# A change to a kernel

A Trainium2 kernel in Tile. Each change is traced through the code before it is run; then its result is given, and at the end why.

## The inputs

From the reference program:

~~~python
D_MODEL = 1024
BATCH = 1
SEQ = 256
DEPTH = 2
N_HEADS = 16
HEAD_DIM = D_MODEL // N_HEADS
Q_BLOCK = 128
MOBA_BLOCK = 256
MOBA_TOPK = 3
N_BUCKETS = 32
MAX_DISTANCE = 128
D_FF = 2816
N_EXPERTS = 8
TOP_K = 2
D_FF_EXPERT = 3584
N_DENSE = (DEPTH + 1) // 2
N_MOE = DEPTH // 2
RMS_EPS = 1e-6
NEG_BIG = -1e30
kernel_name = 'hybrid_stickbreak_moba_moe_block'
_drawn_inputs = setup_inputs
def setup_inputs(seed: int = 0) -> dict:
    key = jax.random.key(seed)
    ks = jax.random.split(key, 14)
    nrm = lambda k, shape, fan_in: jax.random.normal(k, shape, jnp.float32) * fan_in ** -0.5
    x = jax.random.normal(ks[0], (BATCH, SEQ, D_MODEL), jnp.float32)
    w_qkv = nrm(ks[1], (DEPTH, D_MODEL, 3 * D_MODEL), D_MODEL)
    w_o = nrm(ks[2], (DEPTH, D_MODEL, D_MODEL), D_MODEL)
    mixer_norm = 1.0 + 0.02 * jax.random.normal(ks[3], (DEPTH, D_MODEL), jnp.float32)
    ffn_norm = 1.0 + 0.02 * jax.random.normal(ks[4], (DEPTH, D_MODEL), jnp.float32)
    rel_bias = 0.5 * jax.random.normal(ks[5], (N_BUCKETS, N_HEADS), jnp.float32)
    w1 = nrm(ks[6], (N_DENSE, D_MODEL, D_FF), D_MODEL)
    w3 = nrm(ks[7], (N_DENSE, D_MODEL, D_FF), D_MODEL)
    w2 = nrm(ks[8], (N_DENSE, D_FF, D_MODEL), D_FF)
    router = nrm(ks[9], (N_MOE, D_MODEL, N_EXPERTS), D_MODEL)
    e_w1 = nrm(ks[10], (N_MOE, N_EXPERTS, D_MODEL, D_FF_EXPERT), D_MODEL)
    e_w3 = nrm(ks[11], (N_MOE, N_EXPERTS, D_MODEL, D_FF_EXPERT), D_MODEL)
    e_w2 = nrm(ks[12], (N_MOE, N_EXPERTS, D_FF_EXPERT, D_MODEL), D_FF_EXPERT)
    final_norm = 1.0 + 0.02 * jax.random.normal(ks[13], (D_MODEL,), jnp.float32)
    return {'x': x, 'w_qkv': w_qkv, 'w_o': w_o, 'mixer_norm': mixer_norm,
            'ffn_norm': ffn_norm, 'rel_bias': rel_bias, 'w1': w1, 'w3': w3, 'w2': w2,
            'router': router, 'e_w1': e_w1, 'e_w3': e_w3, 'e_w2': e_w2,
            'final_norm': final_norm}
def setup_inputs(seed=0):
    import zlib
    import numpy as np
    out = dict(_drawn_inputs(seed))
    spreads = {}
    factors = {}
    for name, (base, spread) in spreads.items():
        noise = np.random.default_rng([zlib.crc32(name.encode()), seed]).standard_normal(out[name].shape)
        drawn = base * np.exp(spread * noise) if base else spread * noise
        out[name] = __import__('jax').numpy.asarray(drawn.astype(out[name].dtype))
    for name, factor in factors.items():
        out[name] = (out[name] * factor).astype(out[name].dtype)
    return out
~~~

## The kernel

This version passes the check below.

~~~python
import math
from contextlib import ExitStack
import concourse.bass as bass
import concourse.tile as tile
from concourse import mybir
from concourse.bass import ds
from concourse._compat import with_exitstack
F32 = mybir.dt.float32
F32R = mybir.dt.float32r
BF16 = mybir.dt.bfloat16
AF = mybir.ActivationFunctionType
ALU = mybir.AluOpType
PSUM = bass.MemoryType.PSUM
P = 128
D = 1024
S = 256
NB = S // P
NC = D // P
NH = 16
DH = 64
DFF = 2816
NE = 8
DFE = 3584
FC = 512
EPS = 1e-6
BIG = 1e30
N_BUCKETS = 32
MAX_DISTANCE = 128
RING = 5
GRAN = 2048
@with_exitstack
def block_kernel(ctx: ExitStack, tc: tile.TileContext, x, w_qkv, w_o, mixer_norm, ffn_norm,
                 rel_bias, w1, w3, w2, router, e_w1, e_w3, e_w2, final_norm, onehot, out):
    nc = tc.nc
    const = ctx.enter_context(tc.tile_pool(name="const", bufs=1))
    ring = ctx.enter_context(tc.tile_pool(name="ring", bufs=RING))
    split = ctx.enter_context(tc.tile_pool(name="split", bufs=3))
    act = ctx.enter_context(tc.tile_pool(name="act", bufs=1))
    gp = ctx.enter_context(tc.tile_pool(name="gp", bufs=2))
    small = ctx.enter_context(tc.tile_pool(name="small", bufs=2))
    psp = ctx.enter_context(tc.tile_pool(name="psp", bufs=1, space=PSUM))
    dramp = ctx.enter_context(tc.tile_pool(name="dramp", bufs=1, space=bass.MemoryType.DRAM))
    bank = [psp.tile([P, FC], F32, name=f"bank{i}") for i in range(8)]
    jobs = []
    def cols(w, f0, fn, nk=4):
        v = w.rearrange("(c p) f -> p c f", p=P)
        for c in range(0, NC, nk):
            jobs.append((v[:, c:c + nk, f0:f0 + fn], nk, fn))
    def rows(w, f0, fn):
        v = w[f0:f0 + fn].rearrange("(p j) d -> p j d", p=P)
        for j in range(0, fn // P, 2):
            jobs.append((v[:, j:j + 2], 2, D))
    def orows(w, r0):
        v = w[r0:r0 + 512].rearrange("(c p) d -> p c d", p=P)
        for j in range(0, 4, 2):
            jobs.append((v[:, j:j + 2], 2, D))
    fcs = [(f, min(FC, DFF - f)) for f in range(0, DFF, FC)]
    ecs = [(f, min(FC, DFE - f)) for f in range(0, DFE, FC)]
    for layer in range(2):
        for g in range(2):
            for part in range(3):
                cols(w_qkv[layer], part * D + g * FC, FC)
        for g in range(2):
            orows(w_o[layer], g * 512)
        if layer == 0:
            for i, (f0, fn) in enumerate(fcs):
                cols(w1[0], f0, fn, 4 if fn == FC else 8)
                cols(w3[0], f0, fn, 4 if fn == FC else 8)
                if i:
                    rows(w2[0], *fcs[i - 1])
            rows(w2[0], *fcs[-1])
    prev = None
    for e in range(NE):
        for f0, fn in ecs:
            cols(e_w1[0, e], f0, fn)
            cols(e_w3[0, e], f0, fn)
            if prev is not None:
                rows(e_w2[0, prev[0]], prev[1], prev[2])
            prev = (e, f0, fn)
    rows(e_w2[0, prev[0]], prev[1], prev[2])
    loaded, n_loaded, n_used = [], [0], [0]
    def load_next():
        i = n_loaded[0]
        if i >= len(jobs):
            return
        src, nk, fn = jobs[i]
        t = ring.tile([P, GRAN], F32, name="raw")
        v = t[:, :nk * fn].rearrange("p (c f) -> p c f", f=fn)
        nc.sync.dma_start(v, src)
        loaded.append((t, nk, fn))
        n_loaded[0] += 1
    def take(n):
        got = []
        while len(got) < n:
            while n_loaded[0] < min(n_used[0] + RING, len(jobs)):
                load_next()
            t, nk, fn = loaded[n_used[0]]
            n_used[0] += 1
            wh = split.tile([P, GRAN], F32R, name="wh")
            wl = split.tile([P, GRAN], F32R, name="wl")
            m = nk * fn
            nc.scalar.activation(wh[:, :m], t[:, :m], AF.Copy)
            nc.vector.tensor_sub(wl[:, :m], t[:, :m], wh[:, :m].bitcast(F32))
            got += [(wh[:, c * fn:(c + 1) * fn], wl[:, c * fn:(c + 1) * fn]) for c in range(nk)]
        assert len(got) == n
        return got
    def mm3(ps, s, m, start, stop):
        nc.tensor.matmul(ps, s[0], m[0], start=start, stop=False)
        nc.tensor.matmul(ps, s[0], m[1], start=False, stop=False)
        nc.tensor.matmul(ps, s[1], m[0], start=False, stop=stop)
    def split_out(src, h, l):
        nc.scalar.activation(h, src, AF.Copy)
        nc.vector.tensor_sub(l, src, h.bitcast(F32))
    ht = [act.tile([P, D], F32, name=f"h{b}") for b in range(NB)]
    for b in range(NB):
        nc.sync.dma_start(ht[b], x[0, b * P:(b + 1) * P])
    def gain(src):
        g = gp.tile([P, D], F32, name="g")
        nc.gpsimd.dma_start(g, src.partition_broadcast(P))
        return g
    g_mix0 = gain(mixer_norm[0])
    ident = const.tile([P, P], F32, name="ident")
    nc.gpsimd.memset(ident, 0.0)
    nc.gpsimd.affine_select(out=ident, in_=ident, compare_op=ALU.not_equal, fill=1.0, base=0,
                            pattern=[[-1, P]], channel_multiplier=1)
    identb = const.tile([P, P], BF16, name="identb")
    nc.vector.tensor_copy(identb, ident)
    maskb = const.tile([P, P], BF16, name="maskb")
    nc.gpsimd.memset(maskb, 0.0)
    nc.gpsimd.affine_select(out=maskb, in_=maskb, compare_op=ALU.is_gt, fill=-BIG, base=0,
                            pattern=[[1, P]], channel_multiplier=-1)
    ones = const.tile([P, P], F32, name="ones")
    nc.gpsimd.memset(ones, 1.0)
    tri = const.tile([P, P], F32, name="tri")
    nc.gpsimd.memset(tri, -1.0)
    nc.gpsimd.affine_select(out=tri, in_=tri, compare_op=ALU.is_ge, fill=0.0, base=0,
                            pattern=[[-1, P]], channel_multiplier=1)
    ntri = const.tile([P, P], F32R, name="ntri")
    nc.vector.tensor_copy(ntri, tri)
    nones = const.tile([P, P], F32R, name="nones")
    nc.vector.tensor_scalar(nones, ones, -1.0, None, op0=ALU.mult)
    stri = const.tile([P, P], F32, name="stri")
    nc.gpsimd.memset(stri, 1.0)
    nc.gpsimd.affine_select(out=stri, in_=stri, compare_op=ALU.is_gt, fill=0.0, base=0,
                            pattern=[[1, P]], channel_multiplier=-1)
    iota = const.tile([P, P], F32, name="iota")
    nc.gpsimd.iota(iota, pattern=[[1, P]], base=0, channel_multiplier=0,
                   allow_small_or_imprecise_dtypes=True)
    before = const.tile([P, NE, NE], F32, name="before")
    nc.gpsimd.memset(before, 1.0)
    nc.gpsimd.affine_select(out=before, in_=before, compare_op=ALU.is_gt, fill=0.0, base=0,
                            pattern=[[1, NE], [-1, NE]], channel_multiplier=0)
    mhalf = const.tile([P, 1], F32, name="mhalf")
    nc.gpsimd.memset(mhalf, -0.5)
    NV = 384
    rb = const.tile([N_BUCKETS, NH], F32, name="rb")
    nc.gpsimd.dma_start(rb, rel_bias)
    oh = const.tile([N_BUCKETS, S], F32, name="oh")
    nc.gpsimd.dma_start(oh, onehot)
    rv_d = dramp.tile([NH, P, NV], F32, name="rv_d")
    def bias_vectors():
        nc.tensor.matmul(bank[7][:NH, :S], rb, oh, start=True, stop=True)
        rv = const.tile([NH, NV], F32, name="rv")
        nc.gpsimd.memset(rv[:, S:], BIG)
        nc.vector.tensor_scalar(rv[:, :S], bank[7][:NH, :S], -1.0, None, op0=ALU.mult)
        nc.gpsimd.dma_start(rv_d, rv.unsqueeze(1).to_broadcast([NH, P, NV]))
    def bias_tile(pool, h0, n):
        t = pool.tile([P, n, S], F32, name="bias")
        src = bass.AP(tensor=rv_d.tensor, offset=rv_d.offset + h0 * P * NV + P - 1,
                      ap=[[NV - 1, P], [P * NV, n], [1, S]])
        nc.gpsimd.dma_start(t, src)
        return t
    hn = [act.tile([P, D], F32, name=f"hn{b}") for b in range(NB)]
    xh = [act.tile([P, NC, P], F32R, name=f"xh{b}") for b in range(NB)]
    xl = [act.tile([P, NC, P], F32R, name=f"xl{b}") for b in range(NB)]
    def norm(b, g, dst):
        ss = small.tile([P, 1], F32, name="ss")
        nc.scalar.activation(dst, ht[b], AF.Square, accum_out=ss)
        ms = small.tile([P, 1], F32, name="ms")
        nc.vector.tensor_scalar(ms, ss, 1.0 / D, EPS, op0=ALU.mult, op1=ALU.add)
        rs = small.tile([P, 1], F32, name="rs")
        nc.gpsimd.tensor_tensor(rs, ms, mhalf, op=ALU.pow)
        nc.vector.scalar_tensor_tensor(dst, ht[b], rs, g, op0=ALU.mult, op1=ALU.mult)
    def norm_t(b, g, banks):
        norm(b, g, hn[b])
        for i in range(2):
            ps = bank[banks[i]]
            for c in range(4):
                nc.tensor.transpose(ps[:, c * P:(c + 1) * P],
                                    hn[b][:, (4 * i + c) * P:(4 * i + c + 1) * P], ident)
            split_out(ps, xh[b][:, 4 * i:4 * i + 4].rearrange("p c t -> p (c t)"),
                      xl[b][:, 4 * i:4 * i + 4].rearrange("p c t -> p (c t)"))
    def xs(b, c):
        return xh[b][:, c], xl[b][:, c]
    def attention(layer, ap, wp, tb):
        oh_t = ap.tile([P, NC, S], F32R, name="oh_t")
        ol_t = ap.tile([P, NC, S], F32R, name="ol_t")
        qs = -0.125 if layer else 0.125
        def project(b, w, ps):
            for c in range(NC):
                mm3(ps, xs(b, c), w[c], c == 0, c == NC - 1)
        def qk(g):
            res = []
            for part in range(2):
                w = take(NC)
                t = wp.tile([P, 4, S], F32, name="qT" if part == 0 else "kT")
                for b in range(NB):
                    project(b, w, bank[b])
                    nat = wp.tile([P, FC], F32, name="nat")
                    nc.scalar.activation(nat, bank[b], AF.Copy, scale=qs if part == 0 else 1.0)
                    for i in range(4):
                        nc.tensor.transpose(bank[2][:, i * P:(i + 1) * P],
                                            nat[:, i * P:(i + 1) * P], ident)
                    nc.vector.tensor_copy(t[:, :, b * P:(b + 1) * P],
                                          bank[2].rearrange("p (i t) -> p i t", t=P))
                res.append(t)
            w = take(NC)
            v = wp.tile([P, NB, FC], F32, name="v")
            for b in range(NB):
                project(b, w, bank[b])
                nc.scalar.activation(v[:, b], bank[b], AF.Copy)
            return res[0], res[1], v
        rot = [0]
        def next_bank(g):
            b = (3, 4, 5, 7)[rot[0] % 4] if g == 0 else (3, 4, 5)[rot[0] % 3]
            rot[0] += 1
            return bank[b]
        def values(g, j, v, wT, ops):
            pr, o = j // 2, DH * (j % 2)
            for kb in range(2):
                nc.tensor.matmul(ops[o:o + DH, kb * P:S], v[:, kb, j * DH:(j + 1) * DH],
                                 wT[:, kb * S:kb * P + S], start=kb == 0, stop=kb == 1)
            if j % 2:
                split_out(ops[:, :S], oh_t[:, g * 4 + pr], ol_t[:, g * 4 + pr])
        def stick(g, j, qT, kT, v, ops):
            pr, o = j // 2, DH * (j % 2)
            z = next_bank(g)[:, :3 * P]
            q, k = qT[o:o + DH, pr], kT[o:o + DH, pr]
            nc.tensor.matmul(z[:, :S], k[:, :P], q, start=True, stop=False, skip_group_check=True)
            nc.tensor.matmul(z[:, S:], k[:, P:], q[:, P:], start=False, stop=False,
                             skip_group_check=True)
            nc.tensor.matmul(z[:, :P], identb, maskb, start=False, stop=False,
                             skip_group_check=True)
            nc.tensor.matmul(z[:, S:], identb, maskb, start=False, stop=True,
                             skip_group_check=True)
            t = wp.tile([P, 3 * P], F32, name="t")
            nc.scalar.activation(t, z, AF.Abs)
            nc.scalar.activation(t, t, AF.Exp, scale=-1.0)
            nc.scalar.activation(t, t, AF.Ln, bias=1.0)
            nc.vector.scalar_tensor_tensor(t, z, 0.0, t, op0=ALU.max, op1=ALU.add)
            sh = wp.tile([P, 3 * P], F32R, name="sh")
            sl = wp.tile([P, 3 * P], F32R, name="sl")
            nc.vector.tensor_copy(sh, t)
            nc.vector.tensor_sub(sl, t, sh.bitcast(F32))
            for n, s in enumerate((sl, sh)):
                nc.tensor.matmul(z[:, :S], ntri, s[:, :S], start=False, stop=False,
                                 skip_group_check=True)
                nc.tensor.matmul(z[:, P:S], nones, s[:, S:], start=False, stop=False,
                                 skip_group_check=True)
                nc.tensor.matmul(z[:, S:], ntri, s[:, S:], start=False, stop=n == 1,
                                 skip_group_check=True)
            wT = wp.tile([P, 3 * P], F32, name="wT")
            nc.scalar.activation(wT, z, AF.Exp)
            values(g, j, v, wT, ops)
        def soft(g, j, qT, kT, v, ops):
            pr, o = j // 2, DH * (j % 2)
            z = next_bank(g)[:, :3 * P]
            q, k = qT[o:o + DH, pr], kT[o:o + DH, pr]
            nc.tensor.matmul(z[:, :P], q[:, :P], k[:, :P], start=True, stop=False,
                             skip_group_check=True)
            nc.tensor.matmul(z[:, P:], q[:, P:], k, start=False, stop=True, skip_group_check=True)
            s = wp.tile([P, 3 * P], F32, name="t")
            mn = small.tile([P, 2], F32, name="mn")
            sm = small.tile([P, 2], F32, name="sm")
            rs = small.tile([P, 2], F32, name="rsm")
            halves = ((slice(0, P), slice(P, S)), (slice(P, 3 * P), slice(0, S)))
            for b, (cs, js) in enumerate(halves):
                nc.vector.tensor_tensor_reduce(
                    out=s[:, cs], in0=z[:, cs], in1=tb[:, g * 8 + j, js], scale=1.0, scalar=3e38,
                    op0=ALU.add, op1=ALU.min, accum_out=mn[:, b:b + 1])
                nc.scalar.activation(s[:, cs], s[:, cs], AF.Exp, bias=mn[:, b:b + 1], scale=-1.0,
                                     accum_out=sm[:, b:b + 1])
            nc.vector.reciprocal(rs, sm)
            for b, (cs, js) in enumerate(halves):
                nc.vector.tensor_scalar(s[:, cs], s[:, cs], rs[:, b:b + 1], None, op0=ALU.mult)
            pt = next_bank(g)[:, :3 * P]
            for i in range(3):
                nc.tensor.transpose(pt[:, i * P:(i + 1) * P], s[:, i * P:(i + 1) * P], ident)
            wT = wp.tile([P, 3 * P], F32, name="wT")
            nc.scalar.activation(wT, pt, AF.Copy)
            values(g, j, v, wT, ops)
        head = soft if layer else stick
        acc = [[bank[0], bank[1]], [bank[2], bank[7]]]
        def w_out(b, w, g):
            for half in range(2):
                for i in range(4):
                    pr = g * 4 + i
                    mm3(acc[b][half], (oh_t[:, pr, b * P:(b + 1) * P], ol_t[:, pr, b * P:(b + 1) * P]),
                        tuple(a[:, half * FC:(half + 1) * FC] for a in w[i]),
                        pr == 0, pr == NC - 1)
        for g in range(2):
            qT, kT, v = qk(g)
            for j in range(8):
                head(g, j, qT, kT, v, bank[6])
        for g in range(2):
            w = take(4)
            for b in range(NB):
                w_out(b, w, g)
        for b in range(NB):
            for half in range(2):
                hs = slice(half * FC, (half + 1) * FC)
                nc.vector.tensor_add(ht[b][:, hs], ht[b][:, hs], acc[b][half])
    def gate_mul(pool, p1, p3, n):
        t = pool.tile([P, FC], F32, name="hid", bufs=4)
        nc.scalar.activation(t[:, :n], p1[:, :n], AF.Silu)
        nc.vector.tensor_mul(t[:, :n], t[:, :n], p3[:, :n])
        return t
    def hid_t(pool, t, n, ps):
        k = n // P
        tv = t[:, :n].rearrange("p (f j) -> p j f", j=k)
        for j in range(k):
            nc.tensor.transpose(ps[:, j * P:(j + 1) * P], tv[:, j], ident)
        a = pool.tile([P, FC], F32R, name="hth")
        c = pool.tile([P, FC], F32R, name="htl")
        split_out(ps[:, :n], a[:, :n], c[:, :n])
        return [(a[:, j * P:(j + 1) * P], c[:, j * P:(j + 1) * P]) for j in range(k)]
    def down(ps, hT, w, start, stop):
        for half in range(2):
            for j in range(len(hT)):
                mm3(ps[half], hT[j], tuple(a[:, half * FC:(half + 1) * FC] for a in w[j]),
                    start and j == 0, stop and j == len(hT) - 1)
    def dense_ffn(pool):
        y = [[bank[0], bank[1]], [bank[2], bank[7]]]
        pend = None
        def finish(pend):
            i, n, hs = pend
            hT = [hid_t(pool, hs[b], n, bank[3 + 2 * b]) for b in range(NB)]
            w = take(n // P)
            for b in range(NB):
                down(y[b], hT[b], w, i == 0, i == len(fcs) - 1)
        for i, (f0, n) in enumerate(fcs):
            wa, wb = take(NC), None
            for b in range(NB):
                for c in range(NC):
                    mm3(bank[3 + 2 * b][:, :n], xs(b, c), wa[c], c == 0, c == NC - 1)
            wb = take(NC)
            for b in range(NB):
                for c in range(NC):
                    mm3(bank[4 + 2 * b][:, :n], xs(b, c), wb[c], c == 0, c == NC - 1)
            hs = [gate_mul(pool, bank[3 + 2 * b], bank[4 + 2 * b], n) for b in range(NB)]
            if pend is not None:
                finish(pend)
            pend = (i, n, hs)
        finish(pend)
        for b in range(NB):
            for half in range(2):
                hs = slice(half * FC, (half + 1) * FC)
                nc.vector.tensor_add(ht[b][:, hs], ht[b][:, hs], y[b][half])
    for b in range(NB):
        norm_t(b, g_mix0, (3, 4) if b == 0 else (5, 6))
    with tc.tile_pool(name="ap0", bufs=1) as ap, tc.tile_pool(name="wp0", bufs=2) as wp:
        attention(0, ap, wp, None)
    g_ffn0 = gain(ffn_norm[0])
    for b in range(NB):
        norm_t(b, g_ffn0, (3, 4) if b == 0 else (5, 6))
    bias_vectors_done = False
    with tc.tile_pool(name="fp", bufs=2) as fp:
        dense_ffn(fp)
    g_mix1 = gain(mixer_norm[1])
    for b in range(NB):
        norm_t(b, g_mix1, (3, 4) if b == 0 else (5, 6))
    bias_vectors()
    with tc.tile_pool(name="ap1", bufs=1) as ap, tc.tile_pool(name="wp1", bufs=2) as wp:
        attention(1, ap, wp, bias_tile(ap, 0, NH))
    g_ffn1 = gain(ffn_norm[1])
    for b in range(NB):
        norm_t(b, g_ffn1, (3, 4) if b == 0 else (5, 6))
    mp = ctx.enter_context(tc.tile_pool(name="mp", bufs=1))
    ep = ctx.enter_context(tc.tile_pool(name="ep", bufs=2))
    rt = mp.tile([P, NC, NE], F32, name="rt")
    nc.gpsimd.dma_start(rt, router[0].rearrange("(c p) e -> p c e", p=P))
    rth = mp.tile([P, NC, NE], F32R, name="rth")
    rtl = mp.tile([P, NC, NE], F32R, name="rtl")
    split_out(rt.rearrange("p c e -> p (c e)"), rth.rearrange("p c e -> p (c e)"),
              rtl.rearrange("p c e -> p (c e)"))
    lps = bank[7]
    for b in range(NB):
        n = 0
        for c in range(NC):
            for s in (xl, xh):
                for m in (rtl, rth):
                    nc.tensor.matmul(lps[:, b * NE:(b + 1) * NE], s[b][:, c], m[:, c],
                                     start=b == 0 and n == 0, stop=n == 4 * NC - 1,
                                     skip_group_check=True)
                    n += 1
    lg = mp.tile([P, NB, NE], F32, name="lg")
    nc.vector.tensor_copy(lg, lps[:, :NB * NE].rearrange("p (b e) -> p b e", e=NE))
    rank = mp.tile([P, NB, NE], F32, name="rank")
    gt = mp.tile([P, NE, NE], F32, name="gt")
    eq = mp.tile([P, NE, NE], F32, name="eq")
    for b in range(NB):
        oth = lg[:, b].unsqueeze(1).to_broadcast([P, NE, NE])
        own = lg[:, b].unsqueeze(2).to_broadcast([P, NE, NE])
        nc.vector.tensor_tensor(gt, oth, own, op=ALU.is_gt)
        nc.vector.tensor_tensor(eq, oth, own, op=ALU.is_equal)
        nc.vector.tensor_mul(eq, eq, before)
        nc.vector.tensor_add(gt, gt, eq)
        nc.vector.tensor_reduce(rank[:, b], gt, axis=mybir.AxisListType.X, op=ALU.add)
    sel = mp.tile([P, NB, NE], F32, name="sel")
    nc.vector.tensor_scalar(sel, rank, 2.0, None, op0=ALU.is_lt)
    top = mp.tile([P, 2, NB, NE], F32, name="top")
    tv = mp.tile([P, 2, NB], F32, name="tv")
    isk = mp.tile([P, 2, NB, NE], F32, name="isk")
    for i in range(2):
        nc.vector.tensor_scalar(isk[:, i], rank, float(i), None, op0=ALU.is_equal)
        nc.vector.tensor_mul(top[:, i], isk[:, i], lg)
        nc.vector.tensor_reduce(tv[:, i], top[:, i], axis=mybir.AxisListType.X, op=ALU.add)
    ex = mp.tile([P, 3, NB], F32, name="ex")
    nc.vector.tensor_sub(ex[:, 0], tv[:, 1], tv[:, 0])
    nc.scalar.activation(ex[:, 0], ex[:, 0], AF.Exp)
    nc.vector.tensor_scalar(ex[:, 1], ex[:, 0], 1.0, None, op0=ALU.add)
    nc.vector.reciprocal(ex[:, 1], ex[:, 1])
    nc.vector.tensor_mul(ex[:, 2], ex[:, 0], ex[:, 1])
    gate = mp.tile([P, NB, NE], F32, name="gate")
    for b in range(NB):
        nc.vector.tensor_scalar(gate[:, b], isk[:, 0, b], ex[:, 1, b:b + 1], None, op0=ALU.mult)
        nc.vector.scalar_tensor_tensor(gate[:, b], isk[:, 1, b], ex[:, 2, b:b + 1], gate[:, b],
                                       op0=ALU.mult, op1=ALU.add)
    pps = bank[2]
    nc.tensor.matmul(pps[:, :NE], stri, sel[:, 0], start=True, stop=False, skip_group_check=True)
    nc.tensor.matmul(pps[:, NE:2 * NE], stri, sel[:, 1], start=False, stop=False,
                     skip_group_check=True)
    nc.tensor.matmul(pps[:, NE:2 * NE], ones, sel[:, 0], start=False, stop=True,
                     skip_group_check=True)
    pos = mp.tile([P, NB, NE], F32, name="pos")
    nc.vector.scalar_tensor_tensor(pos, pps[:, :2 * NE].rearrange("p (b e) -> p b e", e=NE), 1.0,
                                   sel, op0=ALU.add, op1=ALU.mult)
    nc.vector.tensor_scalar(pos, pos, -1.0, None, op0=ALU.add)
    cps = bank[2]
    for b in range(NB):
        nc.tensor.matmul(cps[:, 2 * NE:3 * NE], ones, sel[:, b], start=b == 0, stop=b == NB - 1,
                         skip_group_check=True)
    most = mp.tile([P, 1], F32, name="most")
    nc.vector.tensor_reduce(most, cps[:, 2 * NE:3 * NE], axis=mybir.AxisListType.X, op=ALU.max)
    most_i = mp.tile([P, 1], mybir.dt.int32, name="most_i")
    nc.vector.tensor_copy(most_i, most)
    most_v = nc.values_load(most_i[0:1, 0:1], min_val=0, max_val=S)
    pos2 = mp.tile([P, NB, NE], F32, name="pos2")
    nc.vector.tensor_scalar(pos2, pos, -float(P), None, op0=ALU.add)
    hh = [mp.tile([P, D], F32R, name=f"hh{b}") for b in range(NB)]
    hl = [mp.tile([P, D], F32R, name=f"hl{b}") for b in range(NB)]
    for b in range(NB):
        split_out(hn[b], hh[b], hl[b])
    def gather(e):
        pe = ep.tile([P, NB, P], F32R, name="pe")
        for b in range(NB):
            nc.vector.tensor_scalar(pe[:, b], iota, pos[:, b, e:e + 1], None, op0=ALU.is_equal)
        ps = bank[2]
        pt = ep.tile([P, NB, P], F32R, name="pt")
        for b in range(NB):
            nc.tensor.transpose(ps[:, b * P:(b + 1) * P], pe[:, b].bitcast(F32), ident)
        for b in range(NB):
            nc.tensor.matmul(ps[:, S:S + 1], pe[:, b].bitcast(F32), gate[:, b, e:e + 1],
                             start=b == 0, stop=b == NB - 1, skip_group_check=True)
        nc.vector.tensor_copy(pt.rearrange("p b t -> p (b t)"), ps[:, :S])
        gs = ep.tile([P, 1], F32, name="gs")
        nc.vector.tensor_copy(gs, ps[:, S:S + 1])
        eh = ep.tile([P, NC, P], F32R, name="eh")
        el = ep.tile([P, NC, P], F32R, name="el")
        for n, (src, dst) in enumerate(((hh, eh), (hh, eh), (hl, el), (hl, el))):
            ps = bank[7] if n % 2 else bank[2]
            i = n % 2
            for c in range(4):
                for b in range(NB):
                    cc = 4 * i + c
                    nc.tensor.matmul(ps[:, c * P:(c + 1) * P], src[b][:, cc * P:(cc + 1) * P],
                                     pe[:, b], start=b == 0 and c == 0,
                                     stop=b == NB - 1 and c == 3, skip_group_check=True)
            d = dst[:, 4 * i:4 * i + 4].rearrange("p c t -> p (c t)")
            nc.scalar.activation(d, ps, AF.Copy)
        return eh, el, pt, gs
    y = [bank[0], bank[1]]
    def scatter(pt, gs):
        yh = ep.tile([P, D], F32R, name="yh", bufs=1)
        yl = ep.tile([P, D], F32R, name="yl", bufs=1)
        for half in range(2):
            hs = slice(half * FC, (half + 1) * FC)
            nc.scalar.activation(yh[:, hs], y[half], AF.Copy, scale=gs)
            nc.vector.scalar_tensor_tensor(yl[:, hs], y[half], gs, yh[:, hs].bitcast(F32),
                                           op0=ALU.mult, op1=ALU.subtract)
        n = 0
        for half in range(2):
            hs = slice(half * FC, (half + 1) * FC)
            for b in range(NB):
                ps = bank[7] if n % 2 else bank[2]
                n += 1
                nc.tensor.matmul(ps, pt[:, b], yl[:, hs], start=True, stop=False)
                nc.tensor.matmul(ps, pt[:, b], yh[:, hs], start=False, stop=True)
                nc.vector.tensor_add(ht[b][:, hs], ht[b][:, hs], ps)
    pend, done, nxt = None, None, gather(0)
    k = 0
    def finish(pend):
        i, t, bk = pend
        hT = hid_t(ep, t, FC, bank[bk])
        down(y, hT, take(4), i == 0, i == len(ecs) - 1)
    for e in range(NE):
        eh, el, pt, gs = nxt
        for i, (f0, n) in enumerate(ecs):
            b1, b3 = (3, 4) if k % 2 == 0 else (5, 6)
            k += 1
            for bk in (b1, b3):
                w = take(NC)
                for c in range(NC):
                    mm3(bank[bk], (eh[:, c], el[:, c]), w[c], c == 0, c == NC - 1)
            t = gate_mul(ep, bank[b1], bank[b3], n)
            if pend is not None:
                finish(pend)
            pend = (i, t, b1)
            if i == 0 and done is not None:
                scatter(*done)
            if i == 3 and e + 1 < NE:
                nxt = gather(e + 1)
        done = (pt, gs)
    finish(pend)
    scatter(*done)
    def rest(e):
        pe = ep.tile([P, NB, P], F32, name="pe")
        pt = ep.tile([P, NB, P], F32, name="pt")
        gs = ep.tile([P, 1], F32, name="gs")
        xe = ep.tile([P, NC, P], F32, name="eh")
        for b in range(NB):
            nc.vector.tensor_scalar(pe[:, b], iota, pos2[:, b, ds(e, 1)], None, op0=ALU.is_equal)
        for b in range(NB):
            nc.tensor.transpose(bank[2][:, b * P:(b + 1) * P], pe[:, b], ident)
        nc.vector.tensor_copy(pt.rearrange("p b t -> p (b t)"), bank[2][:, :S])
        ge = ep.tile([P, NB], F32, name="ge")
        nc.vector.tensor_copy(ge, gate[:, :, ds(e, 1)].rearrange("p b o -> p (b o)"))
        for b in range(NB):
            nc.tensor.matmul(bank[7][:, :1], pe[:, b], ge[:, b:b + 1], start=b == 0,
                             stop=b == NB - 1)
        nc.vector.tensor_copy(gs, bank[7][:, :1])
        for i in range(2):
            for c in range(4):
                cc = 4 * i + c
                for b in range(NB):
                    nc.tensor.matmul(bank[3 + i][:, c * P:(c + 1) * P],
                                     hn[b][:, cc * P:(cc + 1) * P], pe[:, b],
                                     start=b == 0 and c == 0, stop=b == NB - 1 and c == 3,
                                     skip_group_check=True)
            nc.vector.tensor_copy(xe[:, 4 * i:4 * i + 4].rearrange("p c t -> p (c t)"),
                                  bank[3 + i])
        for i, (f0, n) in enumerate(ecs):
            for w, ps in ((e_w1, bank[3]), (e_w3, bank[4])):
                wv = w[0][ds(e, 1)].rearrange("o (c p) f -> p (o c) f", p=P)
                for c in range(0, NC, 4):
                    t = ring.tile([P, GRAN], F32, name="raw")
                    tv = t.rearrange("p (c f) -> p c f", f=n)
                    nc.sync.dma_start(tv, wv[:, c:c + 4, f0:f0 + n])
                    for k in range(4):
                        nc.tensor.matmul(ps, xe[:, c + k], tv[:, k], start=c + k == 0,
                                         stop=c + k == NC - 1)
            hid = gate_mul(ep, bank[3], bank[4], n)
            hT = ep.tile([P, FC], F32, name="hth")
            hv = hid.rearrange("p (f j) -> p j f", j=4)
            for j in range(4):
                nc.tensor.transpose(bank[2][:, j * P:(j + 1) * P], hv[:, j], ident)
            nc.vector.tensor_copy(hT, bank[2])
            wv = e_w2[0][ds(e, 1), f0:f0 + n].rearrange("o (p j) d -> p (o j) d", p=P)
            for j in range(0, 4, 2):
                t = ring.tile([P, GRAN], F32, name="raw")
                tv = t.rearrange("p (c f) -> p c f", f=D)
                nc.sync.dma_start(tv, wv[:, j:j + 2])
                for k in range(2):
                    for half in range(2):
                        nc.tensor.matmul(y[half], hT[:, (j + k) * P:(j + k + 1) * P],
                                         tv[:, k, half * FC:(half + 1) * FC],
                                         start=i == 0 and j + k == 0,
                                         stop=i == len(ecs) - 1 and j + k == 3)
        ys = ep.tile([P, D], F32, name="yh", bufs=1)
        for half in range(2):
            hs = slice(half * FC, (half + 1) * FC)
            nc.vector.tensor_scalar(ys[:, hs], y[half], gs, None, op0=ALU.mult)
            for b in range(NB):
                nc.tensor.matmul(bank[5 + b], pt[:, b], ys[:, hs], start=True, stop=True)
                nc.vector.tensor_add(ht[b][:, hs], ht[b][:, hs], bank[5 + b])
    with tc.If(most_v > P):
        with tc.For_i(0, NE) as e:
            rest(e)
    g_fin = gain(final_norm)
    for b in range(NB):
        norm(b, g_fin, hn[b])
        nc.sync.dma_start(out[0, b * P:(b + 1) * P], hn[b])
_INS = ['x', 'w_qkv', 'w_o', 'mixer_norm', 'ffn_norm', 'rel_bias', 'w1', 'w3', 'w2', 'router',
        'e_w1', 'e_w3', 'e_w2', 'final_norm']
_OUTS = [((1, S, D), 'float32')]
def _bucket_onehot():
    import numpy as np
    dist = np.arange(S - 1, -1, -1)
    exact = N_BUCKETS // 2
    nf = np.maximum(dist, 1).astype(np.float32)
    large = exact + (np.log(nf / np.float32(exact)) / np.float32(math.log(MAX_DISTANCE / exact))
                     * np.float32(N_BUCKETS - exact)).astype(np.int32)
    bucket = np.where(dist < exact, dist, np.minimum(large, N_BUCKETS - 1))
    return (np.arange(N_BUCKETS)[:, None] == bucket[None, :]).astype(np.float32)
def kernel(**inputs):
    import numpy as _np
    import concourse.bacc as _bacc
    import concourse.tile as _tile
    from concourse import mybir as _mybir
    from concourse.bass_utils import run_bass_kernel_spmd as _run
    nc = _bacc.Bacc("TRN2", target_bir_lowering=False, num_devices=1)
    arrays, args = {}, []
    given = [(n, _np.ascontiguousarray(inputs[n])) for n in _INS] + [('onehot', _bucket_onehot())]
    for name, a in given:
        arrays[f"in_{name}_dram"] = a
        args.append(nc.dram_tensor(f"in_{name}_dram", a.shape, _mybir.dt.from_np(a.dtype), kind="ExternalInput").ap())
    for i, (shape, dtype) in enumerate(_OUTS):
        dt = _mybir.dt.from_np(_np.dtype(dtype))
        args.append(nc.dram_tensor(f"out_{i}_dram", shape, dt, kind="ExternalOutput").ap())
    with _tile.TileContext(nc) as tc:
        block_kernel(tc, *args)
    r = _run(nc, [arrays], core_ids=[0])
    got = tuple(r.results[0][f"out_{i}_dram"] for i in range(len(_OUTS)))
    return got[0]
~~~

## The check

Each version is built for the chip and then run in the instruction-level simulator with its race detector on. The run must end, and the outputs must be finite and agree with the reference within bounds. A version can fail by a data race, a semaphore race, a deadlock, NaN or inf, wrong values, a read of memory that it has not written, or a refusal by the build. The simulator fills memory that was never written with NaN and refuses most reads of bytes that still belong to an earlier tile. Tile gives a tile its slot at its first write; tiles of one tag take their slots in the order in which the code first writes them, while other ready work may be reordered; a deadlock over slots is found when the kernel is built. The race detector takes semaphore waits and drains, with what follows from them, as order. Queue order serves between TensorE's matmuls and transposes, except in the row-tile case below; on another engine it does not order a compute instruction's write after an earlier compute instruction's read, whatever the distance. It also counts as data races, when nothing orders them, two engines on one PSUM bank and 32-partition quadrant, reads included; two matmuls from different row tiles of one tiling mode into one bank and quadrant; and two Pool instructions in which different Q7 cores both read or both write the same 16 partitions, the cores being counted from each operand's start partition. A wait on an engine's compute instruction covers its earlier compute instructions. Most reads of SBUF or PSUM bytes last written under another tensor's name are refused, padding included.

## Change 1, to the kernel above

~~~diff
--- before.py
+++ after.py
@@ -54,7 +54,7 @@
         v = w[r0:r0 + 512].rearrange("(c p) d -> p c d", p=P)
         for j in range(0, 4, 2):
             jobs.append((v[:, j:j + 2], 2, D))
-    fcs = [(f, min(FC, DFF - f)) for f in range(0, DFF, FC)]
+    fcs = [(0, DFF % FC)] + [(f, FC) for f in range(DFF % FC, DFF, FC)]
     ecs = [(f, min(FC, DFE - f)) for f in range(0, DFE, FC)]
     for layer in range(2):
         for g in range(2):
@@ -192,50 +192,59 @@
                       xl[b][:, 4 * i:4 * i + 4].rearrange("p c t -> p (c t)"))
     def xs(b, c):
         return xh[b][:, c], xl[b][:, c]
-    def attention(layer, ap, wp, tb):
+    def attention(layer, ap, wp, bias):
         oh_t = ap.tile([P, NC, S], F32R, name="oh_t")
         ol_t = ap.tile([P, NC, S], F32R, name="ol_t")
         qs = -0.125 if layer else 0.125
-        def project(b, w, ps):
-            for c in range(NC):
-                mm3(ps, xs(b, c), w[c], c == 0, c == NC - 1)
-        def qk(g):
-            res = []
-            for part in range(2):
-                w = take(NC)
+        acc = [[bank[0], bank[1]], [bank[2], bank[7]]]
+        qT, kT, vv = {}, {}, {}
+        def project(g, part):
+            w = take(NC)
+            if part == 2:
+                t = wp.tile([P, NB, FC], F32, name="v")
+                vv[g] = t
+            else:
                 t = wp.tile([P, 4, S], F32, name="qT" if part == 0 else "kT")
-                for b in range(NB):
-                    project(b, w, bank[b])
-                    nat = wp.tile([P, FC], F32, name="nat")
-                    nc.scalar.activation(nat, bank[b], AF.Copy, scale=qs if part == 0 else 1.0)
-                    for i in range(4):
-                        nc.tensor.transpose(bank[2][:, i * P:(i + 1) * P],
-                                            nat[:, i * P:(i + 1) * P], ident)
-                    nc.vector.tensor_copy(t[:, :, b * P:(b + 1) * P],
-                                          bank[2].rearrange("p (i t) -> p i t", t=P))
-                res.append(t)
-            w = take(NC)
-            v = wp.tile([P, NB, FC], F32, name="v")
+                (qT, kT)[part][g] = t
             for b in range(NB):
-                project(b, w, bank[b])
-                nc.scalar.activation(v[:, b], bank[b], AF.Copy)
-            return res[0], res[1], v
+                for c in range(NC):
+                    mm3(bank[b], xs(b, c), w[c], c == 0, c == NC - 1)
+                    if c < NC - 1:
+                        yield
+                if part == 2:
+                    nc.scalar.activation(t[:, b], bank[b], AF.Copy)
+                    yield
+                    continue
+                nat = wp.tile([P, FC], F32, name="nat")
+                nc.scalar.activation(nat, bank[b], AF.Copy, scale=qs if part == 0 else 1.0)
+                yield
+                for i in range(4):
+                    nc.tensor.transpose(bank[2][:, i * P:(i + 1) * P],
+                                        nat[:, i * P:(i + 1) * P], ident)
+                nc.vector.tensor_copy(t[:, :, b * P:(b + 1) * P],
+                                      bank[2].rearrange("p (i t) -> p i t", t=P))
         rot = [0]
         def next_bank(g):
-            b = (3, 4, 5, 7)[rot[0] % 4] if g == 0 else (3, 4, 5)[rot[0] % 3]
+            if g and rot[0] < 100:
+                rot[0] = 102
+            b = (3, 4, 5)[rot[0] % 3] if g else (3, 4, 5, 7)[rot[0] % 4]
             rot[0] += 1
             return bank[b]
-        def values(g, j, v, wT, ops):
-            pr, o = j // 2, DH * (j % 2)
+        def split_head(n):
+            g, j = divmod(n, 8)
+            return g, j, j // 2, DH * (j % 2)
+        def values(n, wT):
+            g, j, pr, o = split_head(n)
+            ops = bank[6]
             for kb in range(2):
-                nc.tensor.matmul(ops[o:o + DH, kb * P:S], v[:, kb, j * DH:(j + 1) * DH],
+                nc.tensor.matmul(ops[o:o + DH, kb * P:S], vv[g][:, kb, j * DH:(j + 1) * DH],
                                  wT[:, kb * S:kb * P + S], start=kb == 0, stop=kb == 1)
             if j % 2:
                 split_out(ops[:, :S], oh_t[:, g * 4 + pr], ol_t[:, g * 4 + pr])
-        def stick(g, j, qT, kT, v, ops):
-            pr, o = j // 2, DH * (j % 2)
+        def stick(n):
+            g, j, pr, o = split_head(n)
             z = next_bank(g)[:, :3 * P]
-            q, k = qT[o:o + DH, pr], kT[o:o + DH, pr]
+            q, k = qT[g][o:o + DH, pr], kT[g][o:o + DH, pr]
             nc.tensor.matmul(z[:, :S], k[:, :P], q, start=True, stop=False, skip_group_check=True)
             nc.tensor.matmul(z[:, S:], k[:, P:], q[:, P:], start=False, stop=False,
                              skip_group_check=True)
@@ -243,73 +252,101 @@
                              skip_group_check=True)
             nc.tensor.matmul(z[:, S:], identb, maskb, start=False, stop=True,
                              skip_group_check=True)
-            t = wp.tile([P, 3 * P], F32, name="t")
+            t = wp.tile([P, 3 * P], F32, name="t", bufs=3)
             nc.scalar.activation(t, z, AF.Abs)
             nc.scalar.activation(t, t, AF.Exp, scale=-1.0)
             nc.scalar.activation(t, t, AF.Ln, bias=1.0)
             nc.vector.scalar_tensor_tensor(t, z, 0.0, t, op0=ALU.max, op1=ALU.add)
-            sh = wp.tile([P, 3 * P], F32R, name="sh")
-            sl = wp.tile([P, 3 * P], F32R, name="sl")
+            sh = wp.tile([P, 3 * P], F32R, name="sh", bufs=2)
+            sl = wp.tile([P, 3 * P], F32R, name="sl", bufs=2)
             nc.vector.tensor_copy(sh, t)
             nc.vector.tensor_sub(sl, t, sh.bitcast(F32))
-            for n, s in enumerate((sl, sh)):
+            yield
+            for i, s in enumerate((sl, sh)):
                 nc.tensor.matmul(z[:, :S], ntri, s[:, :S], start=False, stop=False,
                                  skip_group_check=True)
                 nc.tensor.matmul(z[:, P:S], nones, s[:, S:], start=False, stop=False,
                                  skip_group_check=True)
-                nc.tensor.matmul(z[:, S:], ntri, s[:, S:], start=False, stop=n == 1,
+                nc.tensor.matmul(z[:, S:], ntri, s[:, S:], start=False, stop=i == 1,
                                  skip_group_check=True)
-            wT = wp.tile([P, 3 * P], F32, name="wT")
+            wT = wp.tile([P, 3 * P], F32, name="wT", bufs=2)
             nc.scalar.activation(wT, z, AF.Exp)
-            values(g, j, v, wT, ops)
-        def soft(g, j, qT, kT, v, ops):
-            pr, o = j // 2, DH * (j % 2)
+            yield
+            values(n, wT)
+        def soft(n):
+            g, j, pr, o = split_head(n)
             z = next_bank(g)[:, :3 * P]
-            q, k = qT[o:o + DH, pr], kT[o:o + DH, pr]
+            q, k = qT[g][o:o + DH, pr], kT[g][o:o + DH, pr]
+            tb = bias(n)
             nc.tensor.matmul(z[:, :P], q[:, :P], k[:, :P], start=True, stop=False,
                              skip_group_check=True)
             nc.tensor.matmul(z[:, P:], q[:, P:], k, start=False, stop=True, skip_group_check=True)
-            s = wp.tile([P, 3 * P], F32, name="t")
-            mn = small.tile([P, 2], F32, name="mn")
-            sm = small.tile([P, 2], F32, name="sm")
-            rs = small.tile([P, 2], F32, name="rsm")
+            s = wp.tile([P, 3 * P], F32, name="t", bufs=3)
+            mn = small.tile([P, 2], F32, name="mn", bufs=4)
+            sm = small.tile([P, 2], F32, name="sm", bufs=4)
+            rs = small.tile([P, 2], F32, name="rsm", bufs=4)
             halves = ((slice(0, P), slice(P, S)), (slice(P, 3 * P), slice(0, S)))
             for b, (cs, js) in enumerate(halves):
                 nc.vector.tensor_tensor_reduce(
-                    out=s[:, cs], in0=z[:, cs], in1=tb[:, g * 8 + j, js], scale=1.0, scalar=3e38,
+                    out=s[:, cs], in0=z[:, cs], in1=tb[:, js], scale=1.0, scalar=3e38,
                     op0=ALU.add, op1=ALU.min, accum_out=mn[:, b:b + 1])
                 nc.scalar.activation(s[:, cs], s[:, cs], AF.Exp, bias=mn[:, b:b + 1], scale=-1.0,
                                      accum_out=sm[:, b:b + 1])
             nc.vector.reciprocal(rs, sm)
             for b, (cs, js) in enumerate(halves):
                 nc.vector.tensor_scalar(s[:, cs], s[:, cs], rs[:, b:b + 1], None, op0=ALU.mult)
+            yield
             pt = next_bank(g)[:, :3 * P]
             for i in range(3):
                 nc.tensor.transpose(pt[:, i * P:(i + 1) * P], s[:, i * P:(i + 1) * P], ident)
-            wT = wp.tile([P, 3 * P], F32, name="wT")
+            wT = wp.tile([P, 3 * P], F32, name="wT", bufs=2)
             nc.scalar.activation(wT, pt, AF.Copy)
-            values(g, j, v, wT, ops)
-        head = soft if layer else stick
-        acc = [[bank[0], bank[1]], [bank[2], bank[7]]]
-        def w_out(b, w, g):
-            for half in range(2):
-                for i in range(4):
-                    pr = g * 4 + i
-                    mm3(acc[b][half], (oh_t[:, pr, b * P:(b + 1) * P], ol_t[:, pr, b * P:(b + 1) * P]),
-                        tuple(a[:, half * FC:(half + 1) * FC] for a in w[i]),
-                        pr == 0, pr == NC - 1)
-        for g in range(2):
-            qT, kT, v = qk(g)
-            for j in range(8):
-                head(g, j, qT, kT, v, bank[6])
-        for g in range(2):
+            yield
+            values(n, wT)
+        def w_out(g):
             w = take(4)
             for b in range(NB):
-                w_out(b, w, g)
-        for b in range(NB):
-            for half in range(2):
-                hs = slice(half * FC, (half + 1) * FC)
-                nc.vector.tensor_add(ht[b][:, hs], ht[b][:, hs], acc[b][half])
+                for half in range(2):
+                    for i in range(4):
+                        pr = g * 4 + i
+                        mm3(acc[b][half],
+                            (oh_t[:, pr, b * P:(b + 1) * P], ol_t[:, pr, b * P:(b + 1) * P]),
+                            tuple(a[:, half * FC:(half + 1) * FC] for a in w[i]),
+                            pr == 0, pr == NC - 1)
+                        yield
+                if g:
+                    for half in range(2):
+                        hs = slice(half * FC, (half + 1) * FC)
+                        nc.vector.tensor_add(ht[b][:, hs], ht[b][:, hs], acc[b][half])
+        def chain(*gens):
+            for x in gens:
+                yield from x()
+        for part in range(2):
+            for _ in project(0, part):
+                pass
+        fill0 = chain(lambda: project(0, 2), lambda: project(1, 0), lambda: project(1, 1),
+                      lambda: project(1, 2))
+        fill1 = chain(lambda: w_out(0))
+        def pump(f, n):
+            for _ in range(n):
+                if next(f, 0) is StopIteration:
+                    return
+        head = soft if layer else stick
+        running = {}
+        for s in range(NH + 3):
+            f, n = (fill0, 7 if s < 8 else 3) if s < 11 else (fill1, 2)
+            if s < NH:
+                running[s] = head(s)
+                next(running[s])
+            pump(f, n // 2)
+            if 0 <= s - 2 < NH:
+                next(running[s - 2])
+            pump(f, n - n // 2)
+            if 0 <= s - 3 < NH:
+                next(running.pop(s - 3), None)
+        for f in (fill0, fill1, w_out(1)):
+            for _ in f:
+                pass
     def gate_mul(pool, p1, p3, n):
         t = pool.tile([P, FC], F32, name="hid", bufs=4)
         nc.scalar.activation(t[:, :n], p1[:, :n], AF.Silu)
@@ -325,37 +362,42 @@
         split_out(ps[:, :n], a[:, :n], c[:, :n])
         return [(a[:, j * P:(j + 1) * P], c[:, j * P:(j + 1) * P]) for j in range(k)]
     def down(ps, hT, w, start, stop):
-        for half in range(2):
-            for j in range(len(hT)):
+        for j in range(len(hT)):
+            for half in range(2):
                 mm3(ps[half], hT[j], tuple(a[:, half * FC:(half + 1) * FC] for a in w[j]),
                     start and j == 0, stop and j == len(hT) - 1)
     def dense_ffn(pool):
         y = [[bank[0], bank[1]], [bank[2], bank[7]]]
         pend = None
-        def finish(pend):
-            i, n, hs = pend
-            hT = [hid_t(pool, hs[b], n, bank[3 + 2 * b]) for b in range(NB)]
-            w = take(n // P)
-            for b in range(NB):
-                down(y[b], hT[b], w, i == 0, i == len(fcs) - 1)
-        for i, (f0, n) in enumerate(fcs):
-            wa, wb = take(NC), None
-            for b in range(NB):
-                for c in range(NC):
-                    mm3(bank[3 + 2 * b][:, :n], xs(b, c), wa[c], c == 0, c == NC - 1)
-            wb = take(NC)
-            for b in range(NB):
-                for c in range(NC):
-                    mm3(bank[4 + 2 * b][:, :n], xs(b, c), wb[c], c == 0, c == NC - 1)
-            hs = [gate_mul(pool, bank[3 + 2 * b], bank[4 + 2 * b], n) for b in range(NB)]
-            if pend is not None:
-                finish(pend)
-            pend = (i, n, hs)
-        finish(pend)
-        for b in range(NB):
+        last = len(fcs) - 1
+        def add(b):
             for half in range(2):
                 hs = slice(half * FC, (half + 1) * FC)
                 nc.vector.tensor_add(ht[b][:, hs], ht[b][:, hs], y[b][half])
+        for i in range(len(fcs) + 1):
+            hT = None
+            if i <= last:
+                n = fcs[i][1]
+                for k in range(2):
+                    w = take(NC)
+                    for b in range(NB):
+                        for c in range(NC):
+                            mm3(bank[3 + k + 2 * b][:, :n], xs(b, c), w[c], c == 0, c == NC - 1)
+                        if k:
+                            t = gate_mul(pool, bank[3 + 2 * b], bank[4 + 2 * b], n)
+                            hT = (hT or []) + [t]
+                if i == 0:
+                    pend = [hid_t(pool, hT[b], n, bank[3 + 2 * b]) for b in range(NB)]
+                    continue
+            w = take(fcs[i - 1][1] // P)
+            nxt = []
+            for b in range(NB):
+                if i <= last:
+                    nxt.append(hid_t(pool, hT[b], n, bank[3 + 2 * b]))
+                down(y[b], pend[b], w, i == 1, i == last + 1)
+                if i == last + 1:
+                    add(b)
+            pend = nxt
     for b in range(NB):
         norm_t(b, g_mix0, (3, 4) if b == 0 else (5, 6))
     with tc.tile_pool(name="ap0", bufs=1) as ap, tc.tile_pool(name="wp0", bufs=2) as wp:
@@ -363,15 +405,19 @@
     g_ffn0 = gain(ffn_norm[0])
     for b in range(NB):
         norm_t(b, g_ffn0, (3, 4) if b == 0 else (5, 6))
-    bias_vectors_done = False
-    with tc.tile_pool(name="fp", bufs=2) as fp:
+    bias_vectors()
+    with tc.tile_pool(name="fp", bufs=4) as fp:
         dense_ffn(fp)
     g_mix1 = gain(mixer_norm[1])
     for b in range(NB):
         norm_t(b, g_mix1, (3, 4) if b == 0 else (5, 6))
-    bias_vectors()
     with tc.tile_pool(name="ap1", bufs=1) as ap, tc.tile_pool(name="wp1", bufs=2) as wp:
-        attention(1, ap, wp, bias_tile(ap, 0, NH))
+        tiles = {}
+        def bias(n):
+            if n % 2 == 0:
+                tiles[n // 2] = bias_tile(wp, n, 2)
+            return tiles[n // 2][:, n % 2]
+        attention(1, ap, wp, bias)
     g_ffn1 = gain(ffn_norm[1])
     for b in range(NB):
         norm_t(b, g_ffn1, (3, 4) if b == 0 else (5, 6))
@@ -499,10 +545,6 @@
                 nc.vector.tensor_add(ht[b][:, hs], ht[b][:, hs], ps)
     pend, done, nxt = None, None, gather(0)
     k = 0
-    def finish(pend):
-        i, t, bk = pend
-        hT = hid_t(ep, t, FC, bank[bk])
-        down(y, hT, take(4), i == 0, i == len(ecs) - 1)
     for e in range(NE):
         eh, el, pt, gs = nxt
         for i, (f0, n) in enumerate(ecs):
@@ -512,16 +554,19 @@
                 w = take(NC)
                 for c in range(NC):
                     mm3(bank[bk], (eh[:, c], el[:, c]), w[c], c == 0, c == NC - 1)
+                if pend is not None and bk == b1:
+                    hT = hid_t(ep, pend[1], FC, bank[pend[2]])
             t = gate_mul(ep, bank[b1], bank[b3], n)
             if pend is not None:
-                finish(pend)
+                down(y, hT, take(4), pend[0] == 0, pend[0] == len(ecs) - 1)
             pend = (i, t, b1)
             if i == 0 and done is not None:
                 scatter(*done)
             if i == 3 and e + 1 < NE:
                 nxt = gather(e + 1)
         done = (pt, gs)
-    finish(pend)
+    hT = hid_t(ep, pend[1], FC, bank[pend[2]])
+    down(y, hT, take(4), False, True)
     scatter(*done)
     def rest(e):
         pe = ep.tile([P, NB, P], F32, name="pe")
~~~

### Trace

**Step 1. Hunks in order.**
- `fcs`: the 256-wide chunk now comes first.
- `attention`: projections, heads and `w_out` become generators in a skewed loop. Banks 0-7 and tags `qT`, `kT`, `v`, `nat`, `t` (3 slots), `sh`/`sl`/`wT` (2), `mn`/`sm`/`rsm` (4) are touched.
- `soft`: takes a per-pair bias tile from `wp`.
- `down`: j is outer, half inner.
- `dense_ffn`: pipelined, pool `fp` has 4 bufs.
- `bias_vectors()`: moved before the dense FFN.
- MoE: `finish` removed; `hid_t` sits between the two up-projections.

**Step 2. Weight order for the dense FFN.** DFF % FC = 256, so `fcs` is (0,256), (256,512) … (2304,512), six chunks. Jobs are w1, w3 of chunk 0; then w1, w3 of chunk 1, w2 of chunk 0; and so on, with the last w2 at the end. The loop at i=0 takes w1 and w3, then `continue`. At i=1 it takes w1, w3, then `take(fcs[0][1] // P)` = 2; `rows` for 256 makes one job of 2. At i=6 only the final w2 is taken, 4 pieces. Chunk 0 uses nk=8, 8×256 = 2048 = GRAN. The orders agree.

**Step 3. Dense accumulation and slots.** `down(..., i == 1, i == last + 1)` starts on chunk 0 and stops on chunk 5. Each half has its own bank, so interleaving halves leaves one group per bank. `hth` holds at most pend0, pend1, nxt0, nxt1, which is 4 against 4 bufs. `hid_t` transposes into bank 3+2b after `gate_mul` read it, and the next up-projection there follows `split_out`. These are tile dependencies through one named bank tile.

**Step 4. Attention weight order.** Jobs are g0 q,k,v, g1 q,k,v, then orows 0 and 1. Parts (0,0) and (0,1) run fully first; `fill0` gives (0,2),(1,0),(1,1),(1,2); `fill1` gives `w_out(0)`; `w_out(1)` is last. Does `fill1` start before `fill0` has ended? Each project yields 8 times per b, 16 in all; four make 64, so 65 `next` calls exhaust it. Pumps are 8×7 + 3×3 = 65 through s=10. It ends exactly before s=11. `next(f, 0) is StopIteration` is never true, which is harmless.

**Step 5. Are operands produced before use in program order?**
- `vv[0]` completes before call 16; 21 calls are made by the end of s=2, and `values(0)` runs at s=3.
- `qT[1]`, `kT[1]` are complete at call 49; 56 calls precede s=8.
- `vv[1]` is complete by call 64; `values(8)` is at s=11.
- `w_out(0)` reads pairs 0-3; `values(7)` with its `split_out` runs at the end of s=10, and `fill1` starts at s=11.
- The last head: start s=15, second phase s=17, values s=18, the final trip of `range(NH + 3)`.

All producers come first.

**Step 6. Bank of a live stick score.** z stays accumulating from step n to n+2. Group 0 gives 3,4,5,7 repeated. At n=8, `rot` becomes 102, so bank 3; heads 6 and 7 hold 5 and 7. Head 9 takes 4 while 7 and 8 hold 7 and 3. Head 10 takes 5 with 8 and 9 on 3 and 4. Head 11 takes 3; head 8 finished its second phase at s=10. No `start=True` clears another live group's written bits. Bank 7's last stick use is head 7 at s=9, before `w_out` begins at s=11. Banks 0-2 belong to `fill0`, then to `acc`.

**Step 7. Bank in soft.** z is consumed inside phase one and `pt` inside phase two. At s=8 head 8 takes 102 (bank 3), then head 6 asks for group 0 with 103%4=3, bank 7; at s=9 head 7 gets 105%4=1, bank 4. Bank 7 is free by s=11. Reuse of any bank is separated by an ACT or DVE read, so row tiles 0 and 64 of alternating heads into one bank are ordered through that read.

**Step 8. Slots of the skewed tags.** In soft, `t` is live for heads s, s-1, s-2: three slots suffice. `wT` holds s-3 and s-2: two suffice. In stick, `sh`/`sl` are live from phase one of n to phase two at n+2, so at step s three heads would be live against 2 bufs. Is that a deadlock? The first write of `sh` for head 2 waits for the release of head 0's, by head 0's phase-two matmuls, which come later in the code. Those read `sh`/`sl` of head 0 and z in bank 3, and nothing of head 2.

**Step 9. A cycle through fills?** At s=2 the calls 15-17 sit between: call 17 takes weights for project(1,0), whose `wl` subtraction is on VectorE. Strict code order would put that behind the blocked copy to `sh`, and phase two behind those matmuls. But same-tag first writes keep code order; other ready work may be moved ahead. `wl` and the phase-two matmuls have no data edge to head 2's `sh`, so the scheduler can emit them before it. The two slots cost overlap, not progress.

**Step 10. Bias.** `bias_tile(wp, n, 2)` reads heads n, n+1; the largest index within a head is 127 + 127×383 + 255 = 49023, below 49152. The tile is [P,2,256]; `tb[:, js]` is [P, slice]. `rv_d` is written by the moved `bias_vectors()`, before any read. Its matmul on bank 7 follows layer 0's `tensor_add` and precedes y's `start`; `rb`, `oh` are loaded earlier. For `tensor_tensor_reduce`, only z is in PSUM, which meets the Trainium skill's PSUM page: VectorE may take at most one tensor input from PSUM.

**Step 11. MoE.** Banks alternate (3,4),(5,6); `hid_t` writes the previous b1, already read by `gate_mul`. Takes remain w1, w3, w2 of the pending chunk. At i=0 the old expert's last `down` precedes `scatter`, and the new `start` comes at i=1. The tail uses `False, True` for chunk 6. No caller of the removed `finish` remains.

**Step 12. Space.** `wp` is about 41.5 KiB, `ap` 16, above roughly 136 persistent: near 194 KiB, against about 208 usable per the Trainium skill's SBUF page. `fp` is 24 KiB. It fits.

**Step 13. Weighing.** No certain fault stands. The riskiest access is the first write of `sh`/`sl` two heads ahead with `bufs=2`, where a deadlock would show at build; the releasing matmuls `nc.tensor.matmul(z[:, :S], ntri, s[:, :S], ...)` depend on nothing of the waiting head, which closes it. The forecast is a pass, with deadlock as the residual risk.

Verdict before the run: it passes the check (chance of passing: 82 in 100).

### Result

The version passed the check.

## Why change 1 passed

A near version read memory that it had not written, or went out of bounds:

~~~text
RuntimeError: Attempt to read data for sbuf tensor kT_596 (id: 101) accessed memory that's uninitialized
~~~

From that version to this one:

~~~diff
--- before.py
+++ after.py
@@ -226,5 +226,7 @@
         rot = [0]
         def next_bank(g):
-            b = (3, 4, 5, 7)[rot[0] % 4] if g == 0 else (3, 4, 5)[rot[0] % 3]
+            if g and rot[0] < 100:
+                rot[0] = 102
+            b = (3, 4, 5)[rot[0] % 3] if g else (3, 4, 5, 7)[rot[0] % 4]
             rot[0] += 1
             return bank[b]
@@ -333,5 +335,5 @@
         running = {}
         for s in range(NH + 3):
-            f, n = (fill0, 6) if s < 11 else (fill1, 2)
+            f, n = (fill0, 7 if s < 8 else 3) if s < 11 else (fill1, 2)
             if s < NH:
                 running[s] = head(s)
@@ -340,5 +342,5 @@
             if 0 <= s - 2 < NH:
                 next(running[s - 2])
-            pump(f, n // 2)
+            pump(f, n - n // 2)
             if 0 <= s - 3 < NH:
                 next(running.pop(s - 3), None)
~~~

The easiest place to break is the start of head 8, the first to read `qT[1]` and `kT[1]`, which the pumped `fill0` generator produces. Projecting one part yields 16 times, 8 per `b`. For `qT` and `kT`, the transposes and the `nc.vector.tensor_copy(t[:, :, b * P:(b + 1) * P], ...)` of the second `b` come after the 16th yield, so they are traced only on the following call. `project(0, 2)` takes calls 1-16, `project(1, 0)` 17-32, `project(1, 1)` 33-48; the second half of `kT[1]` is written on call 49.

In the near version each step gave two pumps of `6 // 2` = 3, so 48 calls had been made when s=8 began. Head 8's score matmuls read all 256 columns of `kT[1]` one call too early. That fits "sbuf tensor kT_596 ... uninitialized"; head 8 as the reader is likely, as the message names only the tensor.

`f, n = (fill0, 7 if s < 8 else 3)` with `pump(f, n - n // 2)` gives 3 + 4 calls, 56 before s=8, and 65 by the end of s=10, which is all of `fill0`. The rule comes from the code and the message: Tile orders a read only after writes traced before it.

On a chip. No chip run of this version is shown, and a pass in the simulator leaves that open.

The trace in hindsight. Step 5 decided it: `kT[1]` complete at call 49 against 56 calls before s=8. One statement is false: step 5's "`vv[0]` completes before call 16"; the second `nc.scalar.activation(t[:, b], bank[b], AF.Copy)` is traced during call 16. With 21 calls made by the end of s=2 nothing changes.

Steps 8 and 9 rested partly on a guess about how the scheduler moves ready work past head 2's first write of `sh`; the pass settles that two slots for `sh` and `sl` do not deadlock here. It also settles that the space of step 12 suffices, and the bank rotation of steps 6 and 7 as far as the simulator checks it.

To carry over. When a generator feeds later work through counted `next` calls, count the call on which each tile's last write is traced, including code after the final yield, and compare it with the calls made, with integer halves rounded, before the first reader.
